# A change to a kernel

A Trainium2 kernel in Tile. Each change is traced through the code before it is run; then its result is given, and at the end why.

## The inputs

From the reference program:

~~~python
D_MODEL = 1024
BATCH = 1
SEQ = 256
DEPTH = 1
GRID_W = 64
CTX_LEN = 256
EPS = 1e-6
DN_HEADS = 4
DN_DK = 128
DN_DV = 128
DN_KEY = DN_HEADS * DN_DK
DN_VAL = DN_HEADS * DN_DV
DN_CONV = 3
CHUNK = 64
SC_WIDTH = 512
SC_CONV = 3
FN_GROUPS = 4
FN_GROUP_DIM = 128
FN_WIDTH = FN_GROUPS * FN_GROUP_DIM
N_BRANCH = 3
D_FF = ((8 * D_MODEL // 3 + 255) // 256) * 256
IN_SIZES = (2 * DN_KEY + DN_VAL, DN_VAL, 4 * DN_HEADS, 3 * SC_WIDTH, FN_WIDTH)
N_IN = 2 * DN_KEY + DN_VAL + DN_VAL + 4 * DN_HEADS + 3 * SC_WIDTH + FN_WIDTH
DEPTH_2 = 2
HEAD_DIM = 64
ROPE_BASE = 10000.0
CHUNK_2 = 128
D_RET = D_MODEL // 2
D_MLSTM = D_MODEL // 2
H_RET = D_RET // HEAD_DIM
H_MLSTM = D_MLSTM // HEAD_DIM
CONV_W = 3
AB_IN = 4 * D_RET + 4 * D_MLSTM + 4 * H_MLSTM
AB_SPLITS = tuple(int(s) for s in np.cumsum([D_RET] * 4 + [D_MLSTM] * 4))
H_ATTN = D_MODEL // HEAD_DIM
H_KV = 4
GQA_G = H_ATTN // H_KV
WINDOW = 128
BLK = 128
ATTN_IN = D_MODEL + 2 * H_KV * HEAD_DIM
def setup_inputs(seed=0):
    out = dict(first_inputs(seed))
    for name, value in second_inputs(seed + 1).items():
        if name != "x":
            out[name + "_2"] = value
    return out
def setup_inputs(seed=0):
    import zlib
    import numpy as np
    out = dict(_drawn_inputs(seed))
    spreads = {}
    factors = {'ctx': 12.032,
     'c_ctx': 20.693,
     'norm1_g': 6.198,
     'dn_a_log': 2.978,
     'dn_onorm_g': 35.307,
     'b_gate': 8.0,
     'norm2_g': 8.0,
     'final_g': 2.683,
     'norm_w_2': 5.555,
     'ret_norm_w_2': 8.0,
     'mlstm_conv_b_2': 64.0,
     'mlstm_norm_w_2': 46.26,
     'attn_q_norm_w_2': 21.458,
     'attn_k_norm_w_2': 8.0,
     'attn_sink_2': 8.0}
    for name, (base, spread) in spreads.items():
        noise = np.random.default_rng([zlib.crc32(name.encode()), seed]).standard_normal(out[name].shape)
        drawn = base * np.exp(spread * noise) if base else spread * noise
        out[name] = jnp.asarray(drawn.astype(out[name].dtype))
    for name, factor in factors.items():
        out[name] = (out[name] * factor).astype(out[name].dtype)
    return out
~~~

## The kernel

This version passes the check below. Parts that the changes do not touch are left out, as marked.

~~~python
import heapq
import math
from contextlib import ExitStack
import numpy as np
import concourse.bass as bass
import concourse.tile as tile
from concourse import mybir
F32 = mybir.dt.float32
F32R = mybir.dt.float32r
I32 = mybir.dt.int32
BF16 = mybir.dt.bfloat16
AF = mybir.ActivationFunctionType
ALU = mybir.AluOpType
AX = mybir.AxisListType
PSUM = bass.MemoryType.PSUM
P = 128
T = 256
KD = 8
NFF = 22
FFG = ((0, 8), (8, 8), (16, 6))
PE_MODS = ()
SUMMED = 3
EPS = 1e-6
MAGIC = float(0x5F3759DF)
ROWS = (("c", 1024), ("c_ctx", 1024), ("c_2", 1024), ("c_ctx_2", 1024),
        ("dt_bias", 8), ("a_log", 8), ("lg", 16), ("sink", 16))
COLS = (("b_mod", 48), ("norm1", 8), ("conv", 36), ("onorm", 1), ("scconv", 12), ("b_gate", 24),
        ("norm2", 8), ("final", 8), ("ada_b", 96), ("norm_w", 32), ("retw", 4), ("mconv", 24),
        ("mconvb", 8), ("gate_b", 1), ("mlw", 4), ("qnw", 1), ("knw", 1), ("qnw_s", 1), ("knw_s", 1), ("cvec", 16), ("cvec_2", 16))
def _offsets(spec):
    out, o = {}, 0
    for n, w in spec:
        out[n] = (o, w)
        o += w
    return out, o
ROW_OFF, NROW = _offsets(ROWS)
COL_OFF, NCOL = _offsets(COLS)
def _log1p_coefficients(deg):
    k = np.arange(200)
    e = 0.5 * (1 + np.cos(np.pi * (k + 0.5) / 200))
    f = np.log1p(e) / e
    c = np.polynomial.chebyshev.Chebyshev.fit(2 * e - 1, f, deg, domain=[-1, 1])
    p = c.convert(kind=np.polynomial.Polynomial)
    q = np.polynomial.Polynomial([0.0])
    base = np.polynomial.Polynomial([-1.0, 2.0])
    for i, a in enumerate(p.coef):
        q = q + a * base ** i
    return [float(v) for v in q.coef]
L1P = _log1p_coefficients(10)
def constants():
    f = np.float32
    t = np.arange(P)
    le = (t[:, None] <= t[None, :])
    ge = (t[:, None] >= t[None, :])
    gt = (t[:, None] > t[None, :])
    lt = (t[:, None] < t[None, :])
    ident = np.eye(P)
    ones = np.ones((P, P))
    diff = t[None, :] - t[:, None]
    df = np.stack([np.maximum(diff, 0)] + [128 * n + diff for n in (1, 2, 3)], 1)
    db = np.stack([np.maximum(-diff, 0)] + [128 * n - diff for n in (1, 2, 3)], 1)
    half = np.zeros((P, 2))
    half[:64, 0] = 1
    half[64:, 1] = 1
    pos = np.arange(T)
    inv = (10000.0 ** (-np.arange(16, dtype=f) / 16)).astype(f)
    ang = np.concatenate([(pos // 64).astype(f)[None, :] * inv[:, None],
                          (pos % 64).astype(f)[None, :] * inv[:, None]], 0)
    cos, sin = np.cos(ang), np.sin(ang)
    cosf = np.concatenate([cos, cos, cos, cos], 0)
    sinf = np.concatenate([-sin, sin, -sin, sin], 0)
    s = 1.0 / math.sqrt(T * P)
    al = 2 * np.pi * np.outer(pos, pos) / T
    dft = np.stack([np.concatenate([np.cos(al[i * P:(i + 1) * P]), np.sin(al[i * P:(i + 1) * P])], 1)
                    for i in range(2)], 1)
    ac = 2 * np.pi * np.outer(t, t) / P
    cc = np.stack([np.cos(ac) * s, -np.sin(ac) * s], 1)
    win = np.stack([np.where(t[None, :] > t[:, None], -1e30, 0.0),
                    np.where(t[:, None] > t[None, :], -1e30, 0.0)], 1)
    lsel = np.zeros((P, P))
    pmask = np.zeros((P, 4))
    for d in range(2):
        for h in range(8):
            lsel[32 * d + h, 64 * (h % 2):64 * (h % 2) + 64] = 1
            pmask[32 * d + h, h // 2] = 1
    blocks = [("ident", ident), ("ones", ones), ("le", le), ("ge", ge), ("gt", gt), ("lt", lt),
              ("df", df), ("db", db), ("half", half), ("cos", cosf), ("sin", sinf), ("dft", dft),
              ("cc", cc), ("win", win), ("lsel", lsel), ("pmask", pmask)]
    groups = (("ident", "ones", "le", "ge", "gt", "lt", "half", "lsel", "pmask"), ("dft",), ("cc",),
              ("df", "db"), ("cos", "sin"), ("win",))
    table = {n: np.asarray(a, dtype=f).reshape(P, -1) for n, a in blocks}
    off, o, arrs = {}, 0, []
    for g in groups:
        start = o
        for n in g:
            off[n] = (o, table[n].shape[1], start)
            o += table[n].shape[1]
            arrs.append(table[n])
        off[g] = (start, o - start, start)
    return off, np.ascontiguousarray(np.concatenate(arrs, 1))
CONST_OFF, CONST = constants()
BASE = ("ident", "ones", "le", "ge", "gt", "lt", "half", "lsel", "pmask")
TICK, RINGS = 10240 / 3, ("g", "s")
class VTile:
    def __init__(self, tag, shape, dt):
        self.tag, self.shape, self.dt = tag, list(shape), dt
        self.cells = int(np.prod(shape[1:])) if tag != "dram" else int(np.prod(shape))
        self.log, self.ops, self.real, self.end, self.slot, self.prev = [], [], None, 0.0, None, None
def _groups(side):
    out, cur = [], None
    for tok in side.replace("(", " ( ").replace(")", " ) ").split():
        if tok == "(":
            cur = []
        elif tok == ")":
            out.append(cur)
            cur = None
        elif cur is None:
            out.append([tok])
        else:
            cur.append(tok)
    return out
class View:
    def __init__(self, vt, a, chain, dt):
        self.vt, self.a, self.chain, self.dt = vt, a, chain, dt
        self.shape = a.shape
    def _to(self, a, op, dt=None):
        assert a.base is not None
        return View(self.vt, a, self.chain + (op,), dt or self.dt)
    def __getitem__(self, k):
        return self._to(self.a[k], lambda r: r[k])
    def rearrange(self, pattern, **d):
        lhs, rhs = (_groups(s) for s in pattern.split("->"))
        shape, names = [], []
        for g, n in zip(lhs, self.a.shape):
            known = int(np.prod([d[x] for x in g if x in d] or [1]))
            for x in g:
                shape.append(d[x] if x in d or len(g) > 1 and x in d else n // known)
                names.append(x)
        a = self._view(self.a, shape)
        order = [names.index(x) for g in rhs for x in g]
        a = a.transpose(order)
        it, out = iter(a.shape), []
        for g in rhs:
            out.append(int(np.prod([next(it) for _ in g])))
        return self._to(self._view(a, out), lambda r: r.rearrange(pattern, **d))
    @staticmethod
    def _view(a, shape):
        b = a.view()
        b.shape = tuple(shape)
        return b
    def unsqueeze(self, i):
        return self._to(np.expand_dims(self.a, i), lambda r: r.unsqueeze(i))
    def to_broadcast(self, shape):
        return self._to(np.broadcast_to(self.a, shape), lambda r: r.to_broadcast(shape))
    def bitcast(self, dt):
        return self._to(self.a.view(), lambda r: r.bitcast(dt), dt)
    def real(self):
        r = self.vt.real
        for f in self.chain:
            r = f(r)
        return r
class Engine:
    def __init__(self, rec, name):
        self.rec, self.name = rec, name
    def __getattr__(self, method):
        return lambda *args, **kw: self.rec.add(self.name, method, args, kw)
class Room:
    def __init__(self, n, parts):
        self.parts = parts
        self.slots = [[None, 0, [(0.0, None)] * parts] for _ in range(n)]
    def find(self, vt, t):
        best = None
        for i, (dt, _, parts) in enumerate(self.slots):
# ... lines 174 to 194 left out
    def take(self, vt, t):
        _, _, i, k = self.find(vt, t)
        s = self.slots[i]
        if None not in s[2]:
            s[0], s[1] = vt.dt, s[1] + 1
        vt.prev = max(s[2][k:k + vt.size], key=lambda q: q[0])[1]
        s[2] = s[2][:k] + [None] * vt.size + s[2][k + vt.size:]
        vt.slot = (i, k, s[1])
    def give(self, vt, op):
        i, k, _ = vt.slot
        s = self.slots[i]
        s[2] = s[2][:k] + [(vt.end, op)] * vt.size + s[2][k + vt.size:]
# ... lines 207 to 209 left out
class Recorder:
    ENGINES = ("tensor", "vector", "scalar", "gpsimd", "sync")
    SLACK = {"tensor": 640.0, "vector": 127.0, "scalar": 145.0, "gpsimd": 150.0, "sync": 0.0}
    def __init__(self, slots):
        self.slots, self.ops, self.tiles, self.masks = slots, [], [], {}
        self.bases, self.lanes = {}, {}
        for e in self.ENGINES:
            setattr(self, e, Engine(self, e))
    def tile(self, tag, shape, dt=F32):
        vt = VTile(tag, shape, dt)
        self.tiles.append(vt)
        key = tuple(shape)
        if key not in self.bases:
            self.bases[key] = np.empty(key, np.float32)
        return View(vt, self.bases[key].view(), (), dt)
# ... lines 225 to 241 left out
    def add(self, eng, method, args, kw):
        op = Op()
        op.i, op.eng, op.method, op.args, op.kw = len(self.ops), eng, method, args, kw
        op.succ, op.npred, op.vts, op.ready = {}, 0, [], 0.0
        outs = [args[0]] + ([kw["accum_out"]] if "accum_out" in kw else [])
# ... lines 247 to 250 left out
        for v, w in acc:
# ... lines 252 to 256 left out
            for e in vt.log:
                o, ow, a0, a1, am = e
                if o is not op and (w or ow) and a0 < p1 and p0 < a1 and am & m:
                    same = o.eng == eng
                    lat = 0.0 if same and (eng == "tensor" or not ow) else o.lat
                    if op.i not in o.succ:
                        op.npred += 1
# ... lines 264 to 272 left out
    def cost(self, op):
# ... lines 274 to 276 left out
        psum = any(v.vt.tag in ("g", "s") for v in src)
        op.nbytes, op.lat = 0, self.SLACK[e]
        if op.method == "dma_start":
            op.nbytes = 4 * int(np.prod(out.shape))
            op.dur = 1040.0 if e == "gpsimd" else 60.0
        elif e == "tensor":
            m = int(np.prod(src[0].shape[1:]))
            n = int(np.prod(src[1].shape[1:])) if op.method == "matmul" else 0
# ... lines 285 to 297 left out
        else:
            op.dur = 120 + (1.0 if op.method == "memset" else 3.33) * n
    def mark(self, start, lane="products"):
        self.lanes.setdefault(lane, []).append((start, len(self.ops) - 1))
    def ranks(self):
        rank, then = [0.0] * len(self.ops), {}
        for lane in self.lanes.values():
            for (_, last), (first, _) in zip(lane, lane[1:]):
# ... lines 306 to 318 left out
    def order(self):
        ops, room, load, cap = self.ops, {}, {}, {}
# ... lines 321 to 331 left out
        for k, (n, at, most) in self.peak.items():
# ... lines 333 to 337 left out
        at = {e: 0.0 for e in self.ENGINES}
# ... lines 339 to 360 left out
        while len(out) < len(ops):
# ... lines 362 to 445 left out
            if i == front:
                while front < len(ops) and done[front]:
                    front += 1
                wake = {k for k in blocked if blocked[k]}
# ... lines 450 to 465 left out
    def issue(self, nc, pools):
        m = lambda v: v.real() if isinstance(v, View) else v
        pages = {}
        for op in self.order():
            for vt in op.vts:
# ... lines 471 to 473 left out
                if vt.kind == "page":
                    page, part, epoch = vt.slot
                    if pages.get(page, (None, None))[0] != epoch:
                        pages[page] = epoch, pool.tile([P, PAGE], vt.dt, tag=f"page_{page}", name="page", bufs=1)
                    o = part * (PAGE // PARTS)
                    vt.real = pages[page][1][:, o:o + vt.cells]
                    if len(vt.shape) > 2:
                        d = dict(zip("abcd", vt.shape[1:]))
                        vt.real = vt.real.rearrange(f"p ({' '.join(d)}) -> p {' '.join(d)}", **d)
                else:
                    tag = f"{vt.tag}_{len(self.tiles) + op.i if vt.slot is None else vt.slot[0]}"
                    vt.real = pool.tile(vt.shape, vt.dt, tag=tag, name=tag, bufs=1)
            getattr(getattr(nc, op.eng), op.method)(*[m(a) for a in op.args], **{k: m(v) for k, v in op.kw.items()})
class Pair:
    def __init__(self, H, L):
        self.H, self.L = H, L
    def __getitem__(self, s):
        return Pair(self.H[s], self.L[s])
class Builder:
    def __init__(self, A, out, taps=None, stop=99):
        self.nc = Recorder(SLOTS)
        self.A, self.out, self.taps, self.stop = A, out, taps or {}, stop
        self.kept, self.nkept = self.nc.tile("kept", (P, 768)), 0
        self.junk = self.nc.tile("junk", (P, 1024), BF16)
    def tap(self, name, ap):
        if name in self.taps:
            self.nc.sync.dma_start(self.taps[name], ap)
    def b4(self, shape=(4, T), dt=F32):
        return self.nc.tile("b4", (P, *shape), dt)
    def b2(self, shape=(512,), dt=F32):
        return self.nc.tile("b2", (P, *shape), dt)
    def b1(self, shape=(T,), dt=F32):
        return self.nc.tile("b1", (P, *shape), dt)
    def act(self, n=8):
        ts = [self.b4() for _ in range((n + 3) // 4)]
        return [ts[k // 4][:, k % 4] for k in range(n)]
    def load_act(self, name):
        ts = [self.b4() for _ in range(2)]
        for i in range(2):
            self.nc.sync.dma_start(ts[i], self.A[name][:, 4 * i:4 * i + 4])
        return [ts[k // 4][:, k % 4] for k in range(KD)]
    def pair(self, n=8):
        H = [self.b4(dt=F32R) for _ in range((n + 3) // 4)]
        L = [self.b4(dt=F32R) for _ in range((n + 3) // 4)]
        return Pair([H[k // 4][:, k % 4] for k in range(n)], [L[k // 4][:, k % 4] for k in range(n)])
    def tiny(self, n, dt=F32):
        w = 16 if n <= 16 else 64
        return self.nc.tile(f"y{w}", (P, w), dt)[:, :n]
    def keep(self, shape, name):
        n = int(np.prod(shape))
        a = self.kept[:, self.nkept:self.nkept + n]
        self.nkept += n
        assert self.nkept <= self.kept.shape[1]
        if len(shape) == 1:
            return a
        d = dict(zip("abcd", shape))
        return a.rearrange(f"p ({' '.join(d)}) -> p {' '.join(d)}", **d)
    def psum(self):
        return self.nc.tile("s", (P, 512))
    def load_const(self, group, tag=None):
        o, w, _ = CONST_OFF[group]
        t = self.nc.tile(tag or ("b4" if w > 512 else "b2" if w > 256 else "b1"), (P, w))
        self.nc.sync.dma_start(t, self.A["const"][:, o:o + w])
        for n in group:
            self.const[n] = (t, CONST_OFF[n][0] - CONST_OFF[n][2], CONST_OFF[n][1])
    def c(self, name):
        t, o, w = self.const[name]
        return t[:, o:o + w]
    def col(self, name, i=0, n=1):
        o, w = COL_OFF[name]
        return self.cols[:, o + i:o + i + n]
    def newton(self, src, n, mul, add, outscale=1.0, out=None):
        nc = self.nc
# ... lines 547 to 559 left out
    def log1p_exp_neg_abs(self, x, mk):
        nc = self.nc
        a, e, acc = mk(), mk(), mk()
        nc.vector.scalar_tensor_tensor(a, x, -1.0, x, ALU.mult, ALU.max)
        nc.scalar.activation(e, a, AF.Exp, scale=-1.0)
        nc.vector.tensor_scalar(acc, e, L1P[-1], None, ALU.mult)
        for k in range(len(L1P) - 2, -1, -1):
            nc.vector.scalar_tensor_tensor(acc, acc, L1P[k], e, ALU.add, ALU.mult)
        return acc, e
    def split(self, src, H, L):
        self.nc.scalar.activation(H, src, AF.Copy)
        self.nc.vector.tensor_sub(L, src, H.bitcast(F32))
    def chunk(self, name, idx, n=1024):
        nc = self.nc
        raw = nc.tile("raw", (P, n))
        nc.sync.dma_start(raw, self.A[name][idx])
        H = nc.tile("wh", (P, n), F32R)
        nc.scalar.activation(H, raw, AF.Copy)
        L = nc.tile("wl", (P, n), F32R)
        nc.vector.tensor_sub(L, raw, H.bitcast(F32))
        return H, L
    def mm(self, ps, l, r, first=True, last=True, **k):
        self.nc.tensor.matmul(ps, l, r, start=first, stop=last, skip_group_check=True, **k)
    def mm3(self, ps, w, H, L, x, k, first, last):
        self.mm(ps, H[:, w], x.H[k], first, False)
        self.mm(ps, H[:, w], x.L[k], False, False)
        self.mm(ps, L[:, w], x.H[k], False, last)
    def gemm(self, name, idxs, xs, epi, nk=KD):
        ch = [self.chunk(name, i, nk * P) for i in idxs]
        for s, x in enumerate(xs):
            ps = self.nc.tile("g", (P, len(idxs), T))
            at = len(self.nc.ops)
            for j, (H, L) in enumerate(ch):
                for k in range(nk):
                    self.mm3(ps[:, j], slice(k * P, k * P + P), H, L, x, k, k == 0, k == nk - 1)
            self.nc.mark(at)
            epi(s, ps)
    def gemm4(self, name, idx, xs, epi):
        H, L = self.chunk(name, idx)
        for s, x in enumerate(xs):
            ps = self.nc.tile("g", (P, 2, T))
            at = len(self.nc.ops)
            for j in range(2):
                for k in range(4):
                    self.mm3(ps[:, j], slice((j * 4 + k) * P, (j * 4 + k + 1) * P), H, L, x, k, k == 0, k == 3)
            self.nc.mark(at)
            epi(s, ps)
    def gemm_tok(self, name, j, xs, epi):
        ch = [self.chunk(name, 2 * j + i) for i in range(2)]
        for s, x in enumerate(xs):
            ps = self.nc.tile("g", (P, 2, 256))
            at = len(self.nc.ops)
            for tt in range(2):
                t = slice(tt * P, tt * P + P)
                for k in range(KD):
                    H, L = ch[k // 4]
                    w = slice((k % 4) * 256, (k % 4 + 1) * 256)
                    self.mm(ps[:, tt], x.H[k][:, t], H[:, w], k == 0, False)
                    self.mm(ps[:, tt], x.L[k][:, t], H[:, w], False, False)
                    self.mm(ps[:, tt], x.H[k][:, t], L[:, w], False, k == KD - 1)
            self.nc.mark(at)
            epi(s, ps)
    def mod(self, name, vec, bias, srcs, tag="modw"):
        nc, n = self.nc, len(srcs)
        out = self.keep((n, 8), f"{name}{vec}")
        for j in range(8):
            w = nc.tile(tag, (P, 1024))
            nc.sync.dma_start(w, self.A[name][vec * 8 + j])
            for s in range(n):
                nc.vector.scalar_tensor_tensor(self.junk, w, 1.0, srcs[s], ALU.mult, ALU.mult,
                                               accum_out=out[:, s, j:j + 1])
        for s in range(n):
            nc.vector.tensor_tensor(out[:, s], out[:, s], bias[:, vec * 8:vec * 8 + 8], ALU.add)
        return [out[:, s] for s in range(n)]
    def mod_rows(self, name, vec, bias, cols):
        nc = self.nc
        out = self.keep((2, 8), f"{name}{vec}")
        ps = [self.psum() for _ in range(2)]
        for k in range(KD):
            w = self.b4((1024,))
            nc.sync.dma_start(w, self.A[name][vec * 8 + k])
            for i in range(2):
                self.mm(ps[i][0:2], cols[:, k], w[:, 512 * i:512 * i + 512], k == 0, k == KD - 1)
        r = self.b4((1024,))[0:2]
        nc.scalar.activation(r[:, 0:512], ps[0][0:2], AF.Copy)
        nc.vector.tensor_copy(r[:, 512:1024], ps[1][0:2])
        pt = self.psum()
        for j in range(8):
            nc.tensor.transpose(pt[:, 2 * j:2 * j + 2], r[:, j * P:j * P + P], self.c("ident")[0:2, 0:2])
        for s in range(2):
            nc.vector.tensor_tensor(out[:, s], pt[:, 0:16].rearrange("p (j s) -> p j s", s=2)[:, :, s],
                                    bias[:, vec * 8:vec * 8 + 8], ALU.add)
        return [out[:, s] for s in range(2)]
    def silu_cols(self, name):
        nc, cv, th = self.nc, self.col(name, 0, 16), self.tiny(16)
        nc.scalar.activation(th, cv, AF.Tanh, scale=0.5)
        nc.vector.scalar_tensor_tensor(th, th, 1.0, cv, ALU.add, ALU.mult)
        nc.vector.tensor_scalar(cv, th, 0.5, None, ALU.mult)
        return cv.rearrange("p (k s) -> p k s", s=2)
    def gain(self, scale, g, name):
        o = self.keep((8,), name)
        self.nc.vector.scalar_tensor_tensor(o, scale, 1.0, g, ALU.add, ALU.mult)
        return o
    def load_rows(self, names):
        nc = self.nc
        out = []
        for n in names:
            o, w = ROW_OFF[n]
            r = self.b4((w,))
            nc.sync.dma_start(r, self.A["rows"][:, o:o + w].partition_broadcast(P))
            th = self.b4((w,))
            nc.scalar.activation(th, r, AF.Tanh, scale=0.5)
            nc.vector.scalar_tensor_tensor(th, th, 1.0, r, ALU.add, ALU.mult)
            nc.vector.tensor_scalar(r, th, 0.5, None, ALU.mult)
            out.append(r)
        return out
    def inv_rms(self, x):
        nc = self.nc
        ps = self.psum()
        acc = None
        for q in range(4):
# ... lines 681 to 687 left out
            if q >= SUMMED - 1:
                for j in range(2):
                    for tt in range(2):
                        self.mm(ps[:, tt:tt + 1], (acc if q < SUMMED else sq)[:, j, tt * P:tt * P + P],
                                self.c("ones")[:, 0:1], q == max(SUMMED - 1, 0) and j == 0 and tt == 0, q == 3 and j == 1)
        r = self.newton(ps[:, 0:2], 2, 1.0 / 1024, EPS)
        pr = self.psum()
        for tt in range(2):
            self.mm(pr[:, tt * P:tt * P + P], r[:, tt:tt + 1].to_broadcast([P, P]), self.c("ident"))
        return pr[:, 0:T]
    def modulated(self, x, A, sh):
        nc = self.nc
        R = self.inv_rms(x)
        h = self.pair()
        for k in range(KD):
            t = self.b1()
            nc.vector.scalar_tensor_tensor(t, x[k], A[:, k:k + 1], R, ALU.mult, ALU.mult)
            nc.scalar.activation(h.H[k], t, AF.Identity, bias=sh[:, k:k + 1])
            nc.vector.scalar_tensor_tensor(h.L[k], t, sh[:, k:k + 1], h.H[k].bitcast(F32), ALU.add, ALU.subtract)
        return h
    def residual(self, x, g, i0):
        def f(s, ps):
            for j in range(ps.shape[1]):
                k = i0 + j
                self.nc.vector.scalar_tensor_tensor(x[s][k], ps[:, j], g[s][:, k:k + 1], x[s][k], ALU.mult, ALU.add)
        return f
    def conv(self, src, w, rows, out, bias=None):
        nc = self.nc
        v = lambda a: a.rearrange("p (r t) -> p r t", r=rows)
        n = T // rows
        if bias is None:
            nc.scalar.activation(out, src, AF.Copy, scale=w[1])
        else:
            nc.scalar.activation(out, src, AF.Identity, scale=w[1], bias=bias)
        o, s = v(out), v(src)
        nc.vector.scalar_tensor_tensor(o[:, :, 1:n], s[:, :, 0:n - 1], w[0], o[:, :, 1:n], ALU.mult, ALU.add)
        nc.vector.scalar_tensor_tensor(o[:, :, 0:n - 1], s[:, :, 1:n], w[2], o[:, :, 0:n - 1], ALU.mult, ALU.add)
    def silu2(self, src, out, scale=0.5):
        nc = self.nc
        th = self.b1()
        nc.scalar.activation(th, src, AF.Tanh, scale=scale)
        nc.vector.scalar_tensor_tensor(out, th, 1.0, src, ALU.add, ALU.mult)
    def ffn(self, wi, wo, hs, xs, gs, aside=lambda q: None):
        nc = self.nc
        for q, (k0, nk) in enumerate(FFG):
            gts = [self.pair(nk) for _ in hs]
            n = [0] * len(hs)
            def epi_in(s, ps):
                u, g = self.b1(), self.b1()
                self.silu2(ps[:, 0], u)
                nc.vector.scalar_tensor_tensor(g, u, 0.5, ps[:, 1], ALU.mult, ALU.mult)
                self.split(g, gts[s].H[n[s]], gts[s].L[n[s]])
                n[s] += 1
            for k in range(k0, k0 + nk):
                self.gemm(wi, (2 * k, 2 * k + 1), hs, epi_in)
            aside(q)
            for m in range(0, 8, 2):
                self.gemm(f"{wo}{q}", (m, m + 1), gts, self.residual(xs, gs, m), nk)
    def setup(self):
        nc, A = self.nc, self.A
        self.const = {}
        self.cols = nc.tile("cols", (P, NCOL))
        nc.sync.dma_start(self.cols, A["cols"])
        o = ROW_OFF["dt_bias"][0]
        self.small = nc.tile("small", (P, NROW - o))
        nc.sync.dma_start(self.small, A["rows"][:, o:].partition_broadcast(P))
        self.load_const(BASE, "const")
        self.xt = nc.tile("x", (P, KD, T))
        nc.sync.dma_start(self.xt, A["x"])
        self.x = [self.xt[:, k] for k in range(KD)]
        for n in ("conv", "mconv", "mconvb", "onorm", "retw", "mlw", "b_gate"):
            c = self.col(n, 0, COL_OFF[n][1])
            nc.vector.tensor_scalar(c, c, 0.5, None, ALU.mult)
    def row(self, name):
        o, w = ROW_OFF[name]
        o -= ROW_OFF["dt_bias"][0]
        return self.small[:, o:o + w]
    def block1(self):
        nc, x, col = self.nc, self.x, self.col
        self.c1 = self.load_rows(("c", "c_ctx"))
        bm = col("b_mod", 0, 48)
        cv = self.silu_cols("cvec")
        sc1, csc1 = self.mod_rows("w_mod", 1, bm, cv)
        sh1, csh1 = self.mod("w_mod", 0, bm, self.c1, "b4")
        A1 = self.gain(sc1, col("norm1", 0, 8), "A1")
        A1c = self.gain(csc1, col("norm1", 0, 8), "A1c")
        hx = self.modulated(x, A1, sh1)
        hc = self.modulated(self.load_act("ctx"), A1c, csh1)
        self.load_const(("dft",))
        self.load_const(("cc",))
        self.delta_project(hx, hc)
        (g1,) = self.mod("w_mod", 2, bm, self.c1[:1])
        if self.stop <= 1:
                return
        self.delta_systems()
        if self.stop <= 2:
                return
        zs = self.b4()
        def epi_z(i):
            def f(s, ps):
                for j in range(2):
                    self.silu2(ps[:, j], zs[:, i + j])
            return f
# ... lines 791 to 802 left out
        for i in range(8):
            if i % 2 == 0:
                g0 = [None, None]
                def epi_g0(s, ps):
                    for j in range(2):
                        g0[j] = self.b1()
                        nc.scalar.activation(g0[j], ps[:, j], AF.Tanh, scale=0.5, bias=col("b_gate", i + j))
                self.gemm("w_gate", (16 + i, 17 + i), (hx,), epi_g0)
                def epi_dn(s, ps):
                    for j in range(2):
                        t = self.b1()
                        nc.vector.scalar_tensor_tensor(t, g0[j], 1.0, ps[:, j], ALU.add, ALU.mult)
                        nc.vector.tensor_add(part[i + j], part[i + j], t)
                        self.split(part[i + j], mg.H[i + j], mg.L[i + j])
# ... lines 817 to 819 left out
        for i in range(0, 8, 2):
            self.gemm("w_o", (i, i + 1), (mg,), self.residual((x,), (g1h,), i))
        self.tap("x_mix", self.xt)
        if self.stop <= 3:
            return
# ... lines 825 to 830 left out
        def mods(*vs):
            for v in vs:
                if v in PE_MODS:
                    self.m2[v] = self.mod_rows("ada_w", v, ba, cv2)[:2 if v < 8 else 1]
                else:
                    self.m2[v] = self.mod("ada_w", v, ba, self.c2 if v < 8 else self.c2[:1])
        self.mods = mods
        self.ffn("w_ffn_in", "w_ffn_out", (h2,), (x,), (g2,), lambda q: mods(*((1, 0), (2,), ())[q]))
        R = self.inv_rms(x)
        for k in range(KD):
            nc.vector.scalar_tensor_tensor(x[k], x[k], col("final", k), R, ALU.mult, ALU.mult)
        self.tap("x_b1", self.xt)
    def delta_project(self, hx, hc):
        nc = self.nc
# ... lines 845 to 848 left out
        def part(i0, which, off):
            def epi(s, ps):
                pt = self.psum()
                for j in range(2):
                    y, u = self.b1(), self.b1()
# ... lines 854 to 856 left out
                    for tt in range(2):
                        o = (tt * 2 + j) * P
                        nc.tensor.transpose(pt[:, o:o + P], u[:, tt * P:tt * P + P], self.c("ident"))
                for tt in range(2):
                    t = (0 if s else 2) + tt
                    dst = (self.ktok[t], self.vtok[t], qtok[tt])[which]
                    nc.scalar.activation(dst[:, i0:i0 + 2].rearrange("p h d -> p (h d)"),
                                         pt[:, tt * 2 * P:tt * 2 * P + 2 * P], AF.Copy)
            return epi
        self.gemm("w_ba", (0,), (hx, hc), self.delta_gates())
        for which, off in ((0, 4), (1, 8), (2, 0)):
# ... lines 868 to 872 left out
            toks, dstT = (self.ktok, self.kT) if which == 0 else (qtok, self.qT)
            n, lo = len(toks), 0 if which == 0 else 4
            for t, tok in enumerate(toks):
                sq = self.b2((4, P))
# ... lines 877 to 880 left out
            for t, tok in enumerate(toks):
                nc.vector.tensor_tensor(tok, tok, r[:, 4 * t:4 * t + 4].unsqueeze(2).to_broadcast([P, 4, P]),
                                        ALU.mult)
                pt = self.psum()
                for h in range(4):
                    nc.tensor.transpose(pt[:, h * P:h * P + P], tok[:, h], self.c("ident"))
                nc.scalar.activation(dstT[t].rearrange("p h t -> p (h t)"), pt, AF.Copy)
        self.tap("ktok0", self.ktok[0])
        self.tap("vtok2", self.vtok[2])
        self.tap("qT1", self.qT[1])
    def delta_gates(self):
# ... lines 892 to 894 left out
        def epi(s, ps):
            f = self.b1()
            nc.scalar.activation(f[0:16], ps[0:16, 0], AF.Copy)
            pt = self.psum()
            for tt in range(2):
                nc.tensor.transpose(pt[:, tt * 16:tt * 16 + 16], f[0:16, tt * P:tt * P + P],
                                    self.c("ident")[0:16, 0:16])
            o = 0 if s else 2
            nc.scalar.activation(ba[:, o:o + 2].rearrange("p t c -> p (t c)"), pt[:, 0:32], AF.Copy)
            done.append(s)
            if len(done) == 2:
                self.delta_gates_close(ba)
        return epi
    def delta_gates_close(self, ba):
# ... lines 909 to 932 left out
        ps = self.psum()
        fl = lambda a: a.rearrange("p t h -> p (t h)")
        for d, (inc, exc) in enumerate((("le", "gt"), ("ge", "lt"))):
            for q, m in enumerate((inc, exc, "ones")):
                self.mm(ps[:, q * 32 + d * 16:q * 32 + d * 16 + 16], self.c(m), fl(self.g[:, d]))
        self.eg = self.keep((3, 2, 4, 4), "eg")
        nc.scalar.activation(self.eg.rearrange("p a d t h -> p (a d t h)"), ps[:, 0:96], AF.Exp)
    def delta_systems(self):
        nc = self.nc
        self.Aall = [[self.b4((8, P)) for _ in range(2)] for _ in range(2)]
        self.Asys = [[self.Aall[d][t // 2][:, 4 * (t % 2):4 * (t % 2) + 4] for t in range(4)] for d in range(2)]
        self.attn = [[None, None], [None, None]]
        bc = lambda a: a.unsqueeze(1).to_broadcast([P, 4, P])
        fl = lambda a: a.rearrange("p h d -> p (h d)")
        h4 = lambda a: a.rearrange("p (h d) -> p h d", h=4)
        def decays(t, d, rows, cols):
            r, D = self.b2((4, P)), self.b2((4, P))
            nc.vector.tensor_tensor(r, bc(self.c(cols)), self.g[:, d, t].unsqueeze(2).to_broadcast([P, 4, P]),
                                    ALU.mult)
            ps = self.psum()
            self.mm(ps, self.c(rows), fl(r))
            nc.scalar.activation(fl(D), ps, AF.Exp)
            return D
        for t in range(4):
# ... lines 957 to 959 left out
            for d, (inc, exc, m) in enumerate((("le", "gt", "gt"), ("ge", "lt", "lt"))):
                D = decays(t, d, inc, exc)
                A = self.Asys[d][t]
# ... lines 963 to 975 left out
        ps = self.psum()
# ... lines 977 to 981 left out
    def delta_inverse(self):
        nc = self.nc
        d1 = nc.tile("dram", (2, 4, 16, 32, 32))
# ... lines 985 to 1005 left out
        d2 = nc.tile("dram", (2, 2, 4, 16, 32, 32))
# ... lines 1007 to 1017 left out
    def delta_levels(self, d, t, Tm, Um):
        nc = self.nc
        A, s0 = self.Asys[d][t], d * 16 + t * 4
        U = self.b2((4, P))
# ... lines 1022 to 1027 left out
        ps, ps2 = self.psum(), self.psum()
# ... lines 1029 to 1044 left out
        ps, ps2 = self.psum(), self.psum()
# ... lines 1046 to 1048 left out
            self.mm(ps2[a, 256 + h * 64:256 + h * 64 + 64], U[a, h, a], self.c("ident")[a, a], tile_position=(ta, ta))
# ... lines 1050 to 1059 left out
    def delta_scan(self):
        nc = self.nc
        S = [self.b2((4, P)) for _ in range(2)]
# ... lines 1063 to 1067 left out
        def heads(lhs, rhs):
            ps = self.psum()
            for h in range(4):
                self.mm(ps[:, h * P:h * P + P], lhs[:, h], rhs[:, h])
            return ps
# ... lines 1073 to 1126 left out
                nc.tensor.transpose(pt[:, h * P:h * P + P], o[i][:, h], self.c("ident"))
# ... lines 1128 to 1137 left out
        def epi_u(j):
            def f(s, ps):
                nc.scalar.activation(fu[:, :, 256 * j:256 * j + 256], ps, AF.Copy)
            return f
# ... lines 1142 to 1144 left out
        dft = self.c("dft").rearrange("p (t n) -> p t n", t=2)
        cc = self.c("cc").rearrange("p (a n) -> p a n", a=2)
# ... lines 1147 to 1159 left out
                def epi_g(s, ps):
                    for j in range(2):
                        gt[j] = self.b1()
                        nc.scalar.activation(gt[j], ps[:, j], AF.Tanh, scale=0.5,
                                             bias=self.col("b_gate", gate0 + i + j))
                def epi(s, ps):
                    for j in range(2):
                        t = self.b1() if add else part[i + j]
                        nc.vector.scalar_tensor_tensor(t, gt[j], 1.0, ps[:, j], ALU.add, ALU.mult)
                        if add:
                            nc.vector.tensor_add(part[i + j], part[i + j], t)
# ... lines 1171 to 1175 left out
        def epi_cx(m):
            def f(s, ps):
                a, u = self.b1(), self.b1()
                nc.scalar.activation(a, ps[:, 0], AF.Copy)
                nc.vector.tensor_tensor(u, a, ps[:, 1], ALU.mult)
                self.conv(u, [self.col("scconv", m * 3 + q) for q in range(3)], 4, y4[:, m])
            return f
        def epi_b(m):
            def f(s, ps):
                for j in range(2):
                    u = self.b1()
                    nc.vector.tensor_tensor(u, y4[:, m + j], ps[:, j], ALU.mult)
                    self.split(u, ys.H[m + j], ys.L[m + j])
            return f
# ... lines 1190 to 1194 left out
    def layer0(self):
# ... lines 1196 to 1200 left out
        A = [self.gain(sc[i], nw(0, 0), f"A_l0_{i}") for i in range(2)]
# ... lines 1202 to 1208 left out
        cols = self.mlstm_project(hs)
# ... lines 1210 to 1221 left out
        A = [self.gain(sc[i], nw(0, 1), f"A_l0f_{i}") for i in range(2)]
        hs = [self.modulated(xs[s], A[s], sh[s]) for s in range(2)]
        self.ffn("f2_in0_", "f2_out0_", hs, xs, g2, lambda q: self.mods(*((7, 6), (8, 10), (9, 11))[q]))
    def swapped(self, src, n):
        sw = self.b4((n, T))
        for a, b in ((0, 32), (32, 0), (64, 96), (96, 64)):
            self.nc.gpsimd.dma_start(sw[a:a + 32], src[b:b + 32])
        return sw
    def retention(self, hs):
# ... lines 1231 to 1234 left out
                def epi(s, ps):
                    nc.scalar.activation(dst[s][:, i:i + 2].rearrange("p a t -> p (a t)"),
                                         ps.rearrange("p a t -> p (a t)"), AF.Copy, scale=scale)
# ... lines 1238 to 1245 left out
            def epi(s, ps):
                for tt in range(2):
                    nc.scalar.activation(v[tt + (0 if s else 2)][:, 256 * j:256 * j + 256], ps[:, tt], AF.Copy)
            self.gemm_tok("ab_rv", j, hs, epi)
        for i in (0, 2):
            def epi(s, ps):
                for j in range(2):
                    self.silu2(ps[:, j], rg[s][:, i + j])
# ... lines 1254 to 1257 left out
        for p in range(4):
# ... lines 1259 to 1261 left out
            for e in range(2):
                X = self.ret_decay(2 * p + e)
# ... lines 1264 to 1307 left out
        for p in range(4):
            R = self.psum()
            for t in range(4):
                nc.tensor.transpose(R[:, t * P:t * P + P], rx[t][:, p * P:p * P + P], self.c("ident"))
# ... lines 1312 to 1318 left out
    def ret_decay(self, h):
        nc = self.nc
        X, E = self.b4((8, P)), self.b2((4, P))
# ... lines 1322 to 1338 left out
    def mlstm_project(self, hs):
        nc = self.nc
        gi, gf = self.b2(), self.b2()
        R = slice(0, 40)
        def epi_g(s, ps):
            t = slice(256 * (1 - s), 256 * (2 - s))
            gb = self.col("gate_b")
            nc.scalar.activation(gi[R, t], ps[0:40, 0], AF.Identity, bias=gb[0:40])
            nc.scalar.activation(gf[R, t], ps[64:104, 0], AF.Identity, bias=gb[64:104])
# ... lines 1348 to 1351 left out
                def epi(s, ps):
                    for j in range(2):
                        yv, ct = self.b1(), base + i + j
                        self.conv(ps[:, j], [self.col("mconv", ct * 3 + a) for a in range(3)], 1, yv,
                                  bias=self.col("mconvb", ct))
                        self.silu2(yv, dst[s][:, i + j], 1.0)
# ... lines 1358 to 1362 left out
            def epi(s, ps):
                for tt in range(2):
                    nc.scalar.activation(v[tt + (0 if s else 2)][:, 4 * j:4 * j + 4, 0:64],
                                         ps[:, tt].rearrange("p (h d) -> p h d", h=4), AF.Copy)
            self.gemm_tok("ab_mv", j, hs, epi)
        for i in (0, 2):
            def epi(s, ps):
                nc.scalar.activation(mo[s][:, i:i + 2].rearrange("p a t -> p (a t)"),
                                     ps.rearrange("p a t -> p (a t)"), AF.Tanh, scale=0.5)
            self.gemm("ab_in", (20 + i, 21 + i), hs, epi)
        return q, k, v, mo, self.mlstm_gates(gi, gf, R)
    def mlstm(self, q, k, v, mo, cols):
# ... lines 1375 to 1388 left out
        C = [[None] * 4, [None] * 4]
# ... lines 1390 to 1410 left out
            nc.vector.tensor_scalar(far[:, d], self.c(("gt", "lt")[d]), 1e30, None, ALU.mult)
        for h in range(8):
# ... lines 1413 to 1415 left out
            S = self.psum()
# ... lines 1417 to 1480 left out
    def mlstm_gates(self, gi, gf, R):
        nc = self.nc
        full = lambda: self.b2()
        l1p, _ = self.log1p_exp_neg_abs(gf[R], lambda: full()[R])
# ... lines 1485 to 1492 left out
        def run(a, d, t):
            r = a[32 * d:32 * d + 8]
            lo = t * P
            if d == 0:
                return r[:, lo:lo + P]
            return r[:, lo + P - 1::-1] if lo == 0 else r[:, lo + P - 1:lo - 1:-1]
        for t in range(4):
            for d in range(2):
                nc.vector.tensor_tensor_scan(run(bb, d, t), self.c("ones")[32 * d:32 * d + 8], run(lf, d, t), 0.0,
                                             ALU.mult, ALU.add)
# ... lines 1503 to 1517 left out
        PM, NM, W = full(), full(), full()
# ... lines 1519 to 1526 left out
                nc.tensor.transpose(ps[:, i * 40:i * 40 + 40], src[R, t * P:t * P + P], self.c("ident")[0:40, 0:40])
            nc.vector.tensor_copy(acol[:, t], ps[:, 0:40])
            nc.scalar.activation(ex[:, t].rearrange("p a r -> p (a r)"), ps[:, 40:160], AF.Exp)
        MH, ML = self.b2(dt=F32R)[R], self.b2(dt=F32R)[R]
        self.split(M[R], MH, ML)
        idr = nc.tile("idr", (P, P), F32R)
        nc.vector.tensor_copy(idr, self.c("ident"))
# ... lines 1534 to 1543 left out
            self.mm(ps[:, 0:16], self.c("lsel")[rows], rd[rows].rearrange("p a b -> p (a b)"), tile_position=(32 * d, 0))
            nc.scalar.activation(dec[:, d].rearrange("p t a -> p (t a)"), ps[:, 0:16], AF.Copy)
        return acol, ex, MH, ML, dec, idr
    def layer1(self):
# ... lines 1548 to 1552 left out
        A = [self.gain(sc[i], nw(1, 0), f"A_l1_{i}") for i in range(2)]
# ... lines 1554 to 1562 left out
        A = self.gain(sc, nw(1, 1), "A_l1f")
# ... lines 1564 to 1567 left out
    def attention(self, hx, hc, g1):
# ... lines 1569 to 1576 left out
        def sums(dst, ps, pcol):
            sq = self.b2((2, T))
            nc.scalar.activation(dst, ps, AF.Copy)
            nc.scalar.activation(sq, ps, AF.Square)
            for j in range(2):
                for tt in range(2):
                    o = pcol(j, tt)
                    self.mm(o, sq[:, j, tt * P:tt * P + P], self.c("half"))
        k = [self.b4()[:, 0:2] for _ in range(2)]
        kb = self.b4((2, 512))
        def epi_k(s, ps):
            sums(k[s], ps, lambda j, tt: pk[:, (2 * s + tt) * 4 + 2 * j:(2 * s + tt) * 4 + 2 * j + 2])
        self.gemm("at_in", (8, 9), (hx, hc), epi_k)
        v = [self.b1() for _ in range(4)]
        def epi_v(s, ps):
            for tt in range(2):
                nc.scalar.activation(v[2 * s + tt], ps[:, tt], AF.Copy)
# ... lines 1594 to 1596 left out
            def epi_q(s, ps):
                sums(q[m // 4][:, m % 4:m % 4 + 2], ps,
                     lambda j, tt: pq[:, tt * 16 + 2 * (m + j):tt * 16 + 2 * (m + j) + 2])
            self.gemm("at_in", (m, m + 1), (hx,), epi_q)
        def expand(r, n):
            x = self.b4((16, 64))[:, 0:n]
            nc.vector.tensor_copy(x, r.unsqueeze(2).to_broadcast([P, n, 64]))
            return x.rearrange("p h d -> p (h d)")
        rk = self.newton(pk[:, 0:16], 16, 1.0 / 64, EPS)
        rkx = expand(rk, 16)
        for s in range(2):
            R = self.psum()
# ... lines 1609 to 1611 left out
                    nc.tensor.transpose(R[:, j * T + tt * P:j * T + tt * P + P], rkx[:, o:o + P], self.c("ident"))
# ... lines 1613 to 1620 left out
        for a in range(2):
            for j in range(0, 4, 2):
                R = self.psum()
# ... lines 1624 to 1631 left out
        for a in range(2):
            y = self.pair(4)
            for qt in range(2):
                PT = [[self.b4((2, 4, P)) for _ in range(2)] for _ in range(2)]
# ... lines 1636 to 1664 left out
                            nc.tensor.transpose(pt[:, t * P:t * P + P], pr[e][:, t * P:t * P + P], self.c("ident"))
# ... lines 1666 to 1680 left out
    def roped(self, src, tab, R, dst):
        nc = self.nc
        sw = self.b2((2, T))
        for a, b in ((0, 32), (32, 0), (64, 96), (96, 64)):
            nc.gpsimd.dma_start(sw[a:a + 32], src[b:b + 32])
        t = self.b2((2, T))
        bc = lambda w: w.unsqueeze(1).to_broadcast([P, 2, T])
        nc.vector.tensor_tensor(t, src, bc(tab[0]), ALU.mult)
        nc.vector.tensor_tensor(sw, sw, bc(tab[1]), ALU.mult)
        nc.vector.tensor_add(t, t, sw)
        nc.vector.tensor_tensor(dst, t, R, ALU.mult)
PAGE, PARTS, SPARE, LEAD = 1040, 4, 4, 30e3
SIZES = {"b4": ("page", 4), "b2": ("page", 2), "b1": ("page", 1)}
SLOTS = {"page": 32, "modw": 2, "raw": 4, "wh": 4, "wl": 4, "y16": 8, "y64": 8, "g": 3, "s": 5}
def build(tc, A, out, taps=None, stop=99):
# ... lines 1696 to 1702 left out
    with ExitStack() as es:
        es.enter_context(tc.manual_schedule())
        pool = lambda name, **k: es.enter_context(tc.tile_pool(name=name, bufs=1, **k))
        sb, ps = pool("sbuf"), pool("psum", space=PSUM)
        b.nc.issue(tc.nc, {"sbuf": sb, "g": ps, "s": ps, "dram": pool("scratch", space=bass.MemoryType.DRAM)})
def _cols(a):
    a = np.asarray(a).reshape(-1, P)
    return a.T
def _tiles(w):
    k, m = w.shape
    return w.reshape(k // P, P, m // P, P).transpose(2, 1, 0, 3).reshape(m // P, P, k)
def _tok(w):
    return w.reshape(2, 4, P, -1, 256).transpose(3, 0, 2, 1, 4).reshape(-1, P, 1024)
def _four(w):
    return _tiles(w).reshape(4, 2, P, 512).transpose(0, 2, 1, 3).reshape(4, P, 1024)
# ... lines 1718 to 1758 left out
    gt = _tiles(i["w_gate"][0])
# ... lines 1760 to 1778 left out
    def ffn(name_i, name_o, wi, wo):
        a = _tiles(wi)
        o[name_i] = np.stack([a[:NFF], a[NFF:]], 1).reshape(2 * NFF, P, 1024)
        for q, (k0, nk) in enumerate(FFG):
            o[f"{name_o}{q}"] = _tiles(wo[k0 * P:(k0 + nk) * P])
# ... lines 1784 to 1787 left out
def kernel(**inputs):
# ... lines 1789 to 1792 left out
    A = {n: nc.dram_tensor(f"in_{n}", a.shape, mybir.dt.from_np(a.dtype), kind="ExternalInput").ap()
         for n, a in arrays.items()}
    out = nc.dram_tensor("out", (P, KD, T), F32, kind="ExternalOutput").ap()
# ... lines 1796 to 1801 left out
~~~

## The check

Each version is built for the chip and then run in the instruction-level simulator with its race detector on. The run must end, and the outputs must be finite and agree with the reference within bounds. A version can fail by a data race, a semaphore race, a deadlock, NaN or inf, wrong values, a read of memory that it has not written, or a refusal by the build. The simulator fills memory that was never written with NaN and refuses most reads of bytes that still belong to an earlier tile. Tile gives a tile its slot at its first write; tiles of one tag take their slots in the order in which the code first writes them, while other ready work may be reordered; a deadlock over slots is found when the kernel is built. The race detector takes semaphore waits and drains, with what follows from them, as order. Queue order serves between TensorE's matmuls and transposes, except in the row-tile case below; on another engine it does not order a compute instruction's write after an earlier compute instruction's read, whatever the distance. It also counts as data races, when nothing orders them, two engines on one PSUM bank and 32-partition quadrant, reads included; two matmuls from different row tiles of one tiling mode into one bank and quadrant; and two Pool instructions in which different Q7 cores both read or both write the same 16 partitions, the cores being counted from each operand's start partition. A wait on an engine's compute instruction covers its earlier compute instructions. Most reads of SBUF or PSUM bytes last written under another tensor's name are refused, padding included.

## Change 1, to the kernel above

~~~diff
--- before.py
+++ after.py
@@ -86,7 +86,7 @@
     blocks = [("ident", ident), ("ones", ones), ("le", le), ("ge", ge), ("gt", gt), ("lt", lt),
               ("df", df), ("db", db), ("half", half), ("cos", cosf), ("sin", sinf), ("dft", dft),
               ("cc", cc), ("win", win), ("lsel", lsel), ("pmask", pmask)]
-    groups = (("ident", "ones", "le", "ge", "gt", "lt", "half", "lsel", "pmask"), ("dft",), ("cc",),
+    groups = (("ident", "ones"), ("le", "ge", "gt", "lt", "half", "lsel", "pmask"), ("dft",), ("cc",),
               ("df", "db"), ("cos", "sin"), ("win",))
     table = {n: np.asarray(a, dtype=f).reshape(P, -1) for n, a in blocks}
     off, o, arrs = {}, 0, []
@@ -99,7 +99,7 @@
         off[g] = (start, o - start, start)
     return off, np.ascontiguousarray(np.concatenate(arrs, 1))
 CONST_OFF, CONST = constants()
-BASE = ("ident", "ones", "le", "ge", "gt", "lt", "half", "lsel", "pmask")
+BASE = (("ident", "ones"), ("le", "ge", "gt", "lt", "half", "lsel", "pmask"))
 TICK, RINGS = 10240 / 3, ("g", "s")
 class VTile:
     def __init__(self, tag, shape, dt):
@@ -634,21 +634,26 @@
     def mod_rows(self, name, vec, bias, cols):
         nc = self.nc
         out = self.keep((2, 8), f"{name}{vec}")
-        ps = [self.psum() for _ in range(2)]
+        ps = self.psum()
+        rows = [slice(64 * i, 64 * i + 2) for i in range(2)]
         for k in range(KD):
             w = self.b4((1024,))
             nc.sync.dma_start(w, self.A[name][vec * 8 + k])
+            nc.mark(len(nc.ops) - 1, "loads")
             for i in range(2):
-                self.mm(ps[i][0:2], cols[:, k], w[:, 512 * i:512 * i + 512], k == 0, k == KD - 1)
-        r = self.b4((1024,))[0:2]
-        nc.scalar.activation(r[:, 0:512], ps[0][0:2], AF.Copy)
-        nc.vector.tensor_copy(r[:, 512:1024], ps[1][0:2])
-        pt = self.psum()
-        for j in range(8):
-            nc.tensor.transpose(pt[:, 2 * j:2 * j + 2], r[:, j * P:j * P + P], self.c("ident")[0:2, 0:2])
-        for s in range(2):
-            nc.vector.tensor_tensor(out[:, s], pt[:, 0:16].rearrange("p (j s) -> p j s", s=2)[:, :, s],
-                                    bias[:, vec * 8:vec * 8 + 8], ALU.add)
+                self.mm(ps[rows[i]], cols[:, k], w[:, 512 * i:512 * i + 512], k == 0, k == KD - 1)
+        r = self.b2()
+        nc.scalar.activation(r[rows[0]], ps[rows[0]], AF.Copy)
+        nc.vector.tensor_copy(r[rows[1]], ps[rows[1]])
+        for i in range(2):
+            pt = self.psum()
+            for j in range(4):
+                nc.tensor.transpose(pt[:, 2 * j:2 * j + 2], r[rows[i], j * P:j * P + P],
+                                    self.c("ident")[rows[i], rows[i]])
+            for s in range(2):
+                nc.vector.tensor_tensor(out[:, s, 4 * i:4 * i + 4],
+                                        pt[:, 0:8].rearrange("p (j s) -> p j s", s=2)[:, :, s],
+                                        bias[:, vec * 8 + 4 * i:vec * 8 + 4 * i + 4], ALU.add)
         return [out[:, s] for s in range(2)]
     def silu_cols(self, name):
         nc, cv, th = self.nc, self.col(name, 0, 16), self.tiny(16)
@@ -746,14 +751,17 @@
     def setup(self):
         nc, A = self.nc, self.A
         self.const = {}
+        self.xt = nc.tile("x", (P, KD, T))
+        self.load_const(BASE[0], "const0")
+        for q in range(4):
+            nc.sync.dma_start(self.xt[:, 2 * q:2 * q + 2], A["x"][:, 2 * q:2 * q + 2])
         self.cols = nc.tile("cols", (P, NCOL))
         nc.sync.dma_start(self.cols, A["cols"])
+        nc.mark(0, "loads")
         o = ROW_OFF["dt_bias"][0]
         self.small = nc.tile("small", (P, NROW - o))
         nc.sync.dma_start(self.small, A["rows"][:, o:].partition_broadcast(P))
-        self.load_const(BASE, "const")
-        self.xt = nc.tile("x", (P, KD, T))
-        nc.sync.dma_start(self.xt, A["x"])
+        self.load_const(BASE[1], "const1")
         self.x = [self.xt[:, k] for k in range(KD)]
         for n in ("conv", "mconv", "mconvb", "onorm", "retw", "mlw", "b_gate"):
             c = self.col(n, 0, COL_OFF[n][1])
~~~

### Trace

1. The hunks in order.
 - `groups`/`BASE`: the nine-name constant group becomes `("ident","ones")` plus a seven-name group. The column order of `const` is unchanged.
 - `mod_rows`: one PSUM tile `ps` (tag "s") replaces two. Rows 0:2 and 64:66 are used, the weight loads get a "loads" mark, `r` becomes a b2 tile, and two `pt` tiles of 8 columns replace one of 16.
 - `setup`: `xt` and `const0` come first, x arrives in four DMAs, `cols` follows with `mark(0, "loads")`, then `small`, then `const1`.

2. Constants: do offsets still resolve? With `off[n] = (o, width, start)`, ident is (0,128,0) and ones is (128,128,0), so group 0 is (0,256,0). Group 1 starts at 256 and holds 4·128+2+128+4 = 646 columns: le is (256,128,256) and pmask is (898,4,256). `load_const` copies `[:, o:o+w]` and stores `CONST_OFF[n][0] - CONST_OFF[n][2]`, so le sits at 0 of `const1` and pmask at 642. `BASE[0]` and `BASE[1]` are exactly keys of `off`. The later groups start at 902, as before.

3. Space: 902·4 = 3608 bytes became 1024 + 2584 = 3608 bytes. No growth beyond padding. The tags `const0` and `const1` are not in `SLOTS`, in the same position as `x`, `cols` and `small`; the lines that default such tags are left out.

4. x load: q=0 writes `xt[:, 0:2]`, q=1 writes 2:4, and q=3 writes 6:8. The four cover all 8 planes with no overlap. Both sides have shape [128,2,256]. The readers through `self.x` take `self.xt[:, k]`, and `self.x` is still built in `setup`. Each byte has one writer, and the dependency log in `add` records every piece by region.

5. Reads of constants and cols inside `setup`: the halving loop touches only `self.cols`, loaded above it. `mod_rows` uses `ident` from `const0`, and `ones` is there too. The first users of le, gt and so on come after `setup`. Each name has a DMA ahead of it in program order, under its own tile.

6. Marks. From the printed code, setup issues op 0 (`const0`), ops 1–4 (x) and op 5 (cols), unless left-out lines of build add ops earlier. `nc.mark(0, "loads")` then records (0,5). Inside `mod_rows`, `nc.mark(len(nc.ops) - 1, "loads")` follows the `dma_start`, so it stores (i,i) for that DMA. `ranks` pairs a lane's `last` with the next `first`; here 5 precedes the first weight DMA and each DMA precedes the next. All pairs run forward in program order. Most of `ranks` and `order` is left out; the visible lines give rank, a priority. Dependencies come from `add`, so no data order is removed.

7. The main products: `ps[rows[i]]` is [2,512], `cols[:, k]` is [128,2], and the moving slice is [128,512]. Output is 512 fp32, one 2 KiB bank. Does i=1 destroy i=0's sum? At k=0, i=0 starts with `start=True` on partitions 0:2, then i=1 starts on 64:66. The Trainium skill (PSUM) gives the zero region as the bank × the quadrants written, so i=0 clears quadrant 0 and i=1 clears quadrant 2. At k=3 both accumulate in separate quadrants, and at k=7 both stop. The bits of one group are never cleared by the other.

8. Do the two matmul streams collide? Both contract over 128 partitions, so both use row tile 0; they differ only in column tile, 0 and 64. Different column tiles may share a bank on disjoint partitions; the collision concerns different row tiles. Start 64 is one of the permitted column positions. No `tile_position` is passed, though `delta_levels` does pass one. The Trainium skill (TensorE) says the position must match the operands' start partitions, here (0,64). How the builder fills in an absent one is not printed, so that remains a residual risk of refusal.

9. Evacuation: ScalarE reads `ps[0:2]` into `r[0:2]`; VectorE reads `ps[64:66]` into `r[64:66]`. Same bank, but quadrants 0 and 2, so even simultaneous reads are not a collision. Each read depends on the matmuls of its partitions. Could ScalarE read quadrant 0 while the last i=1 matmul writes quadrant 2? That is also a different quadrant. The writes to `r` are disjoint partitions, fp32, with source and destination at the same start.

10. Transposes. i=0: `r[0:2, j*128:...]` with `ident[0:2,0:2]`. i=1: `r[64:66, ...]` with `ident[64:66, 64:66]`, the 2×2 identity on the same partitions 64:66 as its partner. Contraction starts at 0 and at 64, both legal row positions. These are different row tiles, so do they write one bank? `pt = self.psum()` is inside the i loop: each i has its own tile, and two live PSUM tiles never share a bank. That closes the row-tile collision. A slot reused later passes through its reader's dependency first.

11. Uninitialised bytes: `r` is [128,512] with only four partitions written, but the transposes read exactly 0:2 and 64:66. `ps` is read only where written. `pt[:, 0:8]` is filled by j=0..3 at columns 2j:2j+2 on all 128 partitions. No stale byte is reached.

12. Values: before, output chunk j came from weight column j·128+p. Now chunk 4i+j comes from `r[rows[i], j*P:...]`, which holds weight columns 512·i + j·128, the same number. i=0, j=0 gives chunk 0; i=0, j=3 gives chunk 3; i=1, j=3 gives 7. `rearrange("p (j s) -> p j s", s=2)[:, :, s]` selects column 2j+s, shape [128,4]. The output `out[:, s, 4i:4i+4]` and the bias `vec*8+4i : +4` also have 4 elements. Only one PSUM input is in the `tensor_tensor`. All 16 cells of `out` are written.

13. Slots: tag "s" has five slots; at most `ps` plus two `pt` are live here, against three before. `r` drops from a whole page to half of one: 512 cells in two parts of 260 fits 520. No circular demand for slots arises from these lines.

14. Weighing: grouping, values, quadrants and banks all close. The riskiest new access is the pair of transposes from row tiles 0 and 64, closed by `pt = self.psum()` inside `for i in range(2)`. The remaining doubt is a build refusal over the inferred tile position at partition 64, or something in the left-out ordering code. The forecast is that the version will pass.

Verdict before the run: it passes the check (chance of passing: 82 in 100).

### Result

The version passed the check.

## Why change 1 passed

A near version failed with a data race:

~~~text
PsumBankConflict: PSUM bank conflict (core 0): PE WRITE(s_2_251) and the earlier PE WRITE(s_2_251) both use PSUM bank 2, partitions 0-31, and nothing orders them: the earlier instruction is PE instruction #36 and engine PE is only synchronized with PE instructions through #24. PSUM collision: two Tensor Engine matmuls from different row tiles (stationary operands at SBUF partitions 0 and 64, tiling mode 32x128) write the same PSUM bank quadrant (partitions 0-127 and 0-127) without ordering. The PE array runs different row tiles of one tiling mode concurrently; on trn2 this is NRT error 1004 (PSUM_COLLISION) at 4 or more fp32 columns per matmul and silently wrong sums at 1-2 columns.
[cut]
~~~

From that version to this one (the hunks that bear on the fault; 4 others are left out):

~~~diff
--- before.py
+++ after.py
@@ -645,11 +646,13 @@
         nc.scalar.activation(r[rows[0]], ps[rows[0]], AF.Copy)
         nc.vector.tensor_copy(r[rows[1]], ps[rows[1]])
-        pt = self.psum()
-        for j in range(8):
-            i = rows[j // 4]
-            nc.tensor.transpose(pt[:, 2 * j:2 * j + 2], r[i, j % 4 * P:j % 4 * P + P], self.c("ident")[i, i])
-        for s in range(2):
-            nc.vector.tensor_tensor(out[:, s], pt[:, 0:16].rearrange("p (j s) -> p j s", s=2)[:, :, s],
-                                    bias[:, vec * 8:vec * 8 + 8], ALU.add)
+        for i in range(2):
+            pt = self.psum()
+            for j in range(4):
+                nc.tensor.transpose(pt[:, 2 * j:2 * j + 2], r[rows[i], j * P:j * P + P],
+                                    self.c("ident")[rows[i], rows[i]])
+            for s in range(2):
+                nc.vector.tensor_tensor(out[:, s, 4 * i:4 * i + 4],
+                                        pt[:, 0:8].rearrange("p (j s) -> p j s", s=2)[:, :, s],
+                                        bias[:, vec * 8 + 4 * i:vec * 8 + 4 * i + 4], ALU.add)
         return [out[:, s] for s in range(2)]
     def silu_cols(self, name):
~~~

The version holds because each row tile's transposes get a PSUM tile of their own. In `mod_rows`, `r` carries its two halves at `rows = [slice(64 * i, 64 * i + 2) for i in range(2)]`, so the transposes for i=0 have their stationary operand at SBUF partition 0 and those for i=1 at partition 64. These are different row tiles, and every output covers all 128 partitions, hence all four quadrants.

The near version had one `pt = self.psum()` before `for j in range(8)` with `i = rows[j // 4]`, so j=0..3 and j=4..7 wrote one bank from partitions 0 and 64. Its message names exactly that: "stationary operands at SBUF partitions 0 and 64, tiling mode 32x128", both on "PSUM bank 2", with nothing ordering them. Queue order does not serve across row tiles of one tiling mode that write the same PSUM bank and quadrant; the message states the rule and the PSUM page of the Trainium skill agrees.

Here `pt = self.psum()` stands inside `for i in range(2)`, four transposes per tile, each read by its own `tensor_tensor` pair. The main products share the bank of `ps` safely: both contract over 128 partitions, one row tile, and write quadrants 0 and 2, so neither `start` clears the other's bits.

On a chip. No chip run of this version is shown, and a pass in the simulator leaves that open.

The trace in hindsight. The forecast was right. Step 10 decided it: it named row tiles 0 and 64 and closed the risk with the per-i `pt`, as the near version's message confirms. Steps 7 and 9 correctly separate the `ps` halves by quadrant.

Recounted: 256 + 646 = 902 columns, 3608 bytes; chunk 4i+j matches weight column 512·i + j·128; 512 cells fit 520. 

Step 6 rested on left-out parts of `ranks`, `order` and `build`, step 13 on partly hidden slot code, and step 8 left the absent `tile_position` open. The pass settles for the build and simulator that partition 64 is accepted without one and that the marks and slots make no deadlock.

To carry over. When a change splits TensorE operands over different start partitions, check that matmuls or transposes from different row tiles of one tiling mode write different PSUM tiles wherever their outputs share quadrants, or are ordered by a wait or an explicit drain, since queue order does not separate them.
